# A change to a kernel

A Trainium2 kernel in raw Bass. Each change is traced through the code before it is run; then its result is given, and at the end why.

## The inputs

From the reference program:

~~~python
D_MODEL = 2048
BATCH = 1
SEQ = 256
DEPTH = 2
GRID_W = 64
N_MIXERS = 2
HEAD_DIM = 128
A_HEADS = 16
A_KV_HEADS = 4
ROPE_THETA = 10000.0
A_Q_BLOCK = 128
A_QKV_WIDTH = (A_HEADS + 2 * A_KV_HEADS) * HEAD_DIM
B_GROUPS = ((128, 1), (512, 4), (2048, 16))
B_HEADS_PER_GROUP = 8
B_Q_BLOCK = 64
B_WIDTH = len(B_GROUPS) * B_HEADS_PER_GROUP * HEAD_DIM
B_QKV_WIDTH = 3 * B_WIDTH
REL_BUCKETS = 32
REL_MAX_DISTANCE = 1024
D_FF = 5632
CONV_WIDTH = 3
EPS = 1e-6
NEG_INF = -1e30
N_A_LAYERS = (DEPTH + 1) // 2
N_B_LAYERS = DEPTH // 2
N_MIXERS_2 = 4
GROUP_WIDTH = D_MODEL // N_MIXERS_2
MIX_WIDTH = N_MIXERS_2 * GROUP_WIDTH
N_HEADS = GROUP_WIDTH // HEAD_DIM
Q_BLOCK = 128
RMS_EPS = 1e-6
NEG_INF_2 = -1e30
CMP_LEN = 32
CMP_STRIDE = 16
CMP_HIDDEN = HEAD_DIM
SEL_LEN = 64
SEL_TOPN = 16
WINDOW = 512
FORCED_BONUS = 1e6
MLA_Q_RANK = 384
MLA_KV_RANK = 128
MLA_NOPE = 128
MLA_ROPE = 64
MLA_V = 128
IN_WIDTH = sum(width for _, width in IN_SPLITS)
_drawn_inputs = setup_inputs
def setup_inputs(seed=0):
    out = dict(first_inputs(seed))
    for name, value in second_inputs(seed + 1).items():
        if name != "x":
            out[name + "_2"] = value
    return out
def setup_inputs(seed=0):
    import zlib
    import numpy as np
    out = dict(_drawn_inputs(seed))
    spreads = {}
    factors = {'a_q_gain': 8.0,
     'a_k_gain': 8.0,
     'mix_norm': 6.259,
     'conv_b': 3.063,
     'post_norm_g_2': 2.674,
     'nsa_cmp_pos_k_2': 55.004,
     'nsa_cmp_pos_v_2': 7.559,
     'mla_q_norm_g_2': 8.0,
     'mla_kv_norm_g_2': 8.0}
    for name, (base, spread) in spreads.items():
        noise = np.random.default_rng([zlib.crc32(name.encode()), seed]).standard_normal(out[name].shape)
        drawn = base * np.exp(spread * noise) if base else spread * noise
        out[name] = jnp.asarray(drawn.astype(out[name].dtype))
    for name, factor in factors.items():
        out[name] = (out[name] * factor).astype(out[name].dtype)
    return out
~~~

## The kernel

This version passes the check below. Parts that the changes do not touch are left out, as marked.

~~~python
from contextlib import ExitStack
import concourse.bass as bass
import numpy as np
from concourse import mybir
F32 = mybir.dt.float32
F32R = mybir.dt.float32r
ALU = mybir.AluOpType
ACT = mybir.ActivationFunctionType
AX_X = mybir.AxisListType.X
P = 128
TB = 2
S = TB * P
# ... lines 13 to 33 left out
    def __init__(self, kind, c0, width, chunk=None):
        self.kind, self.c0, self.width, self.chunk = kind, c0, width, chunk
# ... lines 36 to 50 left out
CHUNKS = 34
M0, R0, F0, O0 = 18, 30, 46, 66
OUT_ORDER = (1, 3, 0, 2)
def chunk_columns():
    cols = [None] * CHUNKS
# ... lines 56 to 111 left out
    c.u0 = 0
    c.stages = 0
    c.sems = ExitStack()
    def sb(name, shape, dt=F32):
        return ctx.enter_context(nc.sbuf_tensor(name, shape, dt))
    c.psum = ctx.enter_context(nc.psum_tensor("bank", [P, 8, 512], F32))
    c.bank = [c.psum[:, i, :] for i in range(8)]
# ... lines 119 to 122 left out
    c.high = [sb(f"high{i}", [P, UNIT], F32R) for i in range(SPLIT)]
# ... lines 124 to 146 left out
    c.ssq = sb("sum_squares", [P, 2, TB, 4])
    c.stat = sb("token_stat", [P, 6, TB])
    c.row = sb("token_row", [P, S])
# ... lines 150 to 164 left out
def split_high(c, act, u):
# ... lines 166 to 171 left out
    act.activation(c.high[u % SPLIT][:, 0:n], c.raw[u % RAW][:, 0:n], ACT.Copy).then_inc(c.w_high, 1)
def split_low(c, dve, u):
# ... lines 174 to 177 left out
    dve.tensor_tensor(c.low[u % RAW][:, 0:n], c.raw[u % RAW][:, 0:n],
                      c.high[u % SPLIT][:, 0:n].bitcast(F32), ALU.subtract).then_inc(c.w_low, 1)
def split_view(c, u):
    k, n = c.units[u].shape[1], c.units[u].shape[2]
    return [t[:, 0:k * n].rearrange("p (k n) -> p k n", k=k) for t in (c.high[u % SPLIT], c.low[u % RAW])]
# ... lines 183 to 206 left out
        self.eng, self.sem, self.n = eng, sem, 0
# ... lines 208 to 215 left out
    def sb(name, shape, dt=F32):
        return st.enter_context(c.nc.sbuf_tensor(tag + name, shape, dt))
    before, c.sems = c.sems, ExitStack()
# ... lines 219 to 223 left out
    def sem(name):
        sems.append(c.sems.enter_context(c.nc.semaphore(tag + name)))
        return sems[-1]
    st.callback(end)
    return st, sb, sem
def preload(c, sp, pairs):
    if pairs and c.n_preloads:
        sp.wait_ge(c.preloaded, 16 * c.n_preloads)
    for dst, src in pairs:
# ... lines 233 to 237 left out
class Boundary:
    def __init__(self, c, gain_col, late, kind="add"):
        self.c, self.gain_col, self.late, self.kind = c, gain_col, late, kind
        self.n = len(c.boundaries)
# ... lines 242 to 248 stand in the diff
        return self.c.bank[SUM_BANK[g] + t]
    def cols(self, t, g):
        return self.c.x[:, t, g * 512:(g + 1) * 512]
# ... lines 252 to 256 left out
    def take(self, dve, g):
        c = self.c
        dve.wait_ge(c.w_used, self.unit[g] + 1)
        for t in range(TB):
            dve.tensor_tensor(self.cols(t, g), self.bank(g, t), self.cols(t, g), ALU.add).then_inc(c.x_taken, 1)
    def take_gained(self, dve, g):
        c = self.c
        dve.wait_ge(c.w_used, self.unit[g] + 1)
        for t in range(TB):
            dve.tensor_tensor(self.o[:, t, g * 512:(g + 1) * 512], self.bank(g, t), self.gp[g], ALU.mult).then_inc(c.x_taken, 1)
    def square_sums(self, act, g):
        c = self.c
        act.wait_ge(c.x_taken, self.taken0 + 2 * (g + 1))
        for t in range(TB):
            act.activation(self.bank(g, t), self.bank(g, t), ACT.Square, accum_out=c.ssq[:, 1, t, g:g + 1]).then_inc(c.o_squared, 1)
    def update(self, dve, g):
        c = self.c
        for t in range(TB):
            dve.scalar_tensor_tensor(out=self.cols(t, g), in0=self.o[:, t, g * 512:(g + 1) * 512], scalar=c.stat[:, 5, t:t + 1],
# ... lines 276 to 284 stand in the diff
        dve.wait_ge(c.x_squared, self.squared0 + self.squares_early(g))
# ... lines 286 to 292 stand in the diff
            pe.wait_ge(c.x_loaded[g], 16)
        elif self.kind == "post":
            pe.wait_ge(c.x_updated, 8 * self.posts() + 2 * (g + 1))
        else:
            pe.wait_ge(c.x_taken, self.taken0 + 2 * (g + 1))
# ... lines 298 to 305 left out
        return sum(b.kind in ("post", "end") for b in self.c.boundaries[0:self.n])
    def high(self, act, g):
        c = self.c
        act.wait_ge(c.x_turned, 4 * self.n + g + 1)
        for k in range(4):
            kt = 4 * g + k
            ins = act.activation(c.hh[:, kt, :], self.bank(g, k // 2)[:, k % 2 * S:(k % 2 + 1) * S], ACT.Copy,
                                 scale=c.gain[:, self.gain_col + kt:self.gain_col + kt + 1])
            if k % 2:
                ins.then_inc(c.h_high, 1)
    def low(self, dve, g):
# ... lines 317 to 323 left out
                                           in1=c.hh[:, kt, :].bitcast(F32), op0=ALU.mult, op1=ALU.subtract)
        ins.then_inc(c.h_low, 1)
    def square(self, act, g):
        c = self.c
        if self.kind == "final":
            act.wait_ge(c.x_scaled, 2 * (g + 1))
        else:
            act.wait_ge(c.h_low, 4 * self.n + g + 1)
        for t in range(TB):
            out = self.bank(g, t)
            if self.kind == "load":
                out = c.y[:, (2 * g + t) * 512:(2 * g + t + 1) * 512]
            elif self.kind == "post":
                out = self.o[:, t, g * 512:(g + 1) * 512]
            act.activation(out, self.cols(t, g), ACT.Square, accum_out=c.ssq[:, 0, t, g:g + 1]).then_inc(c.x_squared, 1)
    def await_chunks(self, pe, kt):
        pe.wait_ge(self.c.h_low, 4 * self.n + kt // 4 + 1)
    def sums(self, dve, i):
        c = self.c
        q = c.ssq[:, i, :, :]
# ... lines 344 to 350 left out
    def stats(self, dve):
        c = self.c
        dve.wait_ge(c.x_squared, self.squared0 + self.totals()[1])
        if self.kind != "final":
            self.invert(dve, self.sums(dve, 0), 1.0 / D, c.stat[:, 1, :]).then_inc(c.r_inverted, 1)
            return
        after, ahead = self.sums(dve, 0), self.sums(dve, 1)
# ... lines 358 to 361 left out
    def root(self, act):
        c = self.c
        act.wait_ge(c.r_inverted, self.inverted0 + self.totals()[2])
        if self.kind == "final":
            act.activation(c.stat[:, 5, :], c.stat[:, 2, :], ACT.Sqrt)
        act.activation(c.stat[:, 4, :], c.stat[:, 1, :], ACT.Sqrt).then_inc(c.r_rooted, 1)
# ... lines 368 to 371 left out
    def make_row(self, pe):
        c = self.c
        pe.wait_ge(c.r_rooted, self.n + 1)
        pe.wait_ge(c.x_squared, self.squared0 + self.totals()[1])
# ... lines 376 to 379 left out
    def take_row(self, act):
        c = self.c
        act.wait_ge(c.row_made, self.rows() + 1)
        act.activation(c.row[:, :], c.bank[0][:, 0:S], ACT.Copy).then_inc(c.row_ready, 1)
# ... lines 384 to 387 left out
    def enter_pe(self, pe, s):
        if self.kind == "post":
# ... lines 390 to 392 left out
            elif s < 3:
                self.turn(pe, s + 1)
            elif s == 4:
# ... lines 396 to 402 stand in the diff
            if s == 0:
                self.square_sums(act, 3)
                self.root_sums(act)
                self.high(act, 0)
                self.high(act, 1)
            elif s == 1:
                self.high(act, 2)
                self.square(act, 0)
                self.square(act, 1)
            elif s == 2:
                self.high(act, 3)
                self.square(act, 2)
                self.square(act, 3)
            elif s == 3:
                self.root(act)
# ... lines 418 to 443 stand in the diff
                self.take_gained(dve, 3)
                self.invert_sums(dve)
                self.update(dve, 0)
# ... lines 447 to 451 left out
            elif s < 3:
                self.low(dve, s + 1)
            elif s == 3:
                self.stats(dve)
            return
        if s == 0:
# ... lines 458 to 466 stand in the diff
        dve.wait_ge(c.o_squared, 8 * (self.posts() + 1))
        self.invert(dve, self.sums(dve, 1), 1.0 / D, c.stat[:, 2, :]).then_inc(c.o_inverted, 1)
# ... lines 469 to 473 left out
class Tables:
# ... lines 475 to 485 left out
    def load(self, sp):
# ... lines 487 to 501 left out
        for layer in range(2):
            for chunk, at in enumerate(chunk_columns()):
                if chunk % 2 == 0:
                    row = layer * CHUNKS + chunk
                    sp.dma_start(self.bias_rows[row:row + 2, :],
# ... lines 507 to 513 left out
    def turn(self, pe, k):
        c, bank = self.c, self.c.bank[7]
# ... lines 516 to 520 left out
        elif k < 3:
# ... lines 522 to 534 left out
    def take(self, dve, k):
        c, bank = self.c, self.c.bank[7]
        dve.wait_ge(self.turned, k + 1)
        if k == 0:
            for i in range(2):
                dve.tensor_copy(c.small[i][:, :], bank[:, i * P:i * P + 68])
            rows = bank[:, 2 * P:2 * P + 2 * CHUNKS].rearrange("p (l k) -> p l k", l=2)
            dve.tensor_scalar(c.bcol[:, :, 0:8], rows[:, :, 0:8], P ** -0.5, None, ALU.mult).then_inc(self.taken, 1)
            dve.tensor_copy(c.bcol[:, :, 8:CHUNKS], rows[:, :, 8:CHUNKS]).then_inc(self.taken, 1)
        elif k < 3:
            dve.tensor_copy(c.conv[k - 1][:, :, :],
                            bank[:, 0:8 * FFC].rearrange("p (a k) -> p a k", a=4)).then_inc(self.taken, 2)
        else:
            dve.tensor_copy(self.rows[:, k - 3, :], bank[0:B_HEADS, :]).then_inc(self.taken, 1)
def skew_row(c, act, scratch, row):
    act.wait_ge(c.stored, 16)
    skewed = bass.AP(scratch[1].tensor, row * SKEW, [[2 * S + 1, P], [1, 2 * S]])
    act.dma_start(skewed, scratch[0][row:row + 1, :].broadcast_to([P, 2 * S])).then_inc(c.skewed, 16)
# ... lines 553 to 564 left out
    return act.activation(dst, src, ACT.Copy, scale=factor)
class Side:
    def __init__(self, wait=0, lag=2):
        self.wait, self.lag = wait, lag
        self.before, self.scalar, self.vector, self.jobs = None, {}, {}, {}
def qkv_product(c, consts, n_groups, per_group, take, loads, make_side):
    st, sb, sem = stage(c)
    u0 = c.u0
    n = n_groups * per_group
    bound = Boundary(c, GAIN_MIX, (), "load")
    with st:
# ... lines 576 to 588 left out
        def take_group(dve, g):
            dve.wait_ge(c.w_used, u0 + (g + 1) * per_group)
            bound.await_root(dve)
            for t in range(TB):
                take(dve, g, c.bank[4 + 2 * (g % 2) + t], t, bound).then_inc(taken, 1)
        @block.sync
        def _(sp):
# ... lines 596 to 602 left out
            sp.dma_start(gain_rows[GAIN_END:GAIN_END + KT, :],
                         c.w["final_norm"].rearrange("(k p) -> k p", p=P)).then_inc(g_loaded, 16)
# ... lines 605 to 716 left out
def out_product(c, per_group, bound=None):
    st, sb, sem = stage(c)
    u0 = c.u0
# ... lines 720 to 722 left out
    with st:
# ... lines 724 to 731 left out
        def _(act):
            split_high(c, act, u0 + 1)
            for j in range(n):
                if bound and group_before(j, 1) is not None:
                    bound.high(act, group_before(j, 1))
                if bound and group_before(j, 2) is not None:
                    bound.square(act, group_before(j, 2))
# ... lines 739 to 741 left out
        def _(dve):
            def take(g):
                dve.wait_ge(c.w_used, u0 + (g + 1) * per_group)
                for t in range(TB):
                    cols = c.x[:, t, g * 512:(g + 1) * 512]
                    dve.tensor_tensor(cols, c.bank[SUM_BANK[g] + t], cols, ALU.add)
            split_low(c, dve, u0 + 1)
            for j in range(n):
                g = group_before(j, 0)
                if g is not None:
                    if bound:
                        bound.take(dve, g)
                    else:
                        take(g)
                if j < n - 1:
                    split_low(c, dve, u0 + j + AHEAD)
                if bound and group_before(j, 1) is not None:
                    bound.low(dve, group_before(j, 1))
            if not bound:
                take(3)
        @block.tensor
        def _(pe):
            for g in range(4):
                for q in range(per_group):
                    j = g * per_group + q
                    if bound and group_before(j, 1) is not None:
# ... lines 768 to 779 left out
def ffn(c, layer, enter, leave, scratch=None):
    st, sb, sem = stage(c)
    with st:
# ... lines 783 to 788 left out
        parts = []
        u = c.u0
        for part in FFN_PARTS:
            parts.append((u, (0 if not parts else parts[-1][1] + parts[-1][2]), part // 2, 4 * len(parts)))
# ... lines 793 to 799 left out
        def up_banks(n0):
            return slice(0, 4) if n0 % 2 else slice(4, 8)
        def down_bank(g, t):
# ... lines 803 to 819 stand in the diff
                par = n0 % 2
                for q in range(4):
                    ch = (q // 2) * FFC + 2 * (s0 + n0) + q % 2
                    act.activation(cv[:, par, q, :], v[:, par, q, :], ACT.Identity, bias=taps[:, 3, ch:ch + 1],
                                   scale=taps[:, 1, ch:ch + 1]).then_inc(centred, 1)
            def after(j, u0, s0, n0):
# ... lines 826 to 828 left out
                elif j == 1:
                    act.wait_ge(summed, s0 + n0 + 1)
                    centre(n0, s0)
                elif j == 2:
# ... lines 833 to 835 left out
                elif j == 3:
                    act.wait_ge(gated, s0 + n0 + 1)
                    act.activation(c.yh[:, 2 * n0:2 * n0 + 2, :], sg[:, n0 % 2, :, :], ACT.Copy).then_inc(rounded, 1)
            def leave_scalar(act, j):
                final = leave.kind == "final"
                if j in (1, 2, 4):
# ... lines 842 to 849 stand in the diff
            for u0, s0, slabs, g0 in parts:
                for j in range(4):
                    split_high(c, act, u0 + j + AHEAD)
                    if not g0:
                        enter.enter_act(act, j)
# ... lines 855 to 869 left out
            if scratch:
                for row in range(sum(p[2] for p in parts), B_GROUPS * B_HEADS):
                    skew_row(c, act, scratch, row)
        @block.vector
        def _(dve):
            def after(j, u0, s0, n0):
                par = n0 % 2
                if j == 0:
                    dve.wait_ge(copied, s0 + n0 + 1)
                    dve.tensor_tensor(v[:, par, :, :], c.psum[:, up_banks(n0), 0:S], cv[:, par, :, :], ALU.add).then_inc(added, 1)
                    enter.await_row(dve)
                    dve.wait_ge(added, s0 + n0 + 1)
                    dve.tensor_tensor(v[:, par, :, :], v[:, par, :, :], c.row[:, :].unsqueeze(1).broadcast_to([P, 4, S]),
                                      ALU.mult).then_inc(summed, 1)
                elif j == 1:
# ... lines 885 to 896 left out
                elif j == 2:
                    dve.wait_ge(silu, s0 + n0 + 1)
                    dve.tensor_tensor(sg[:, par, :, :], cv[:, par, 0:2, :], cv[:, par, 2:4, :], ALU.mult).then_inc(gated, 1)
                elif j == 3:
# ... lines 901 to 904 left out
            def take(u0, slabs, g):
                dve.wait_ge(c.w_used, u0 + 4 * slabs + final_unit(slabs, g) + 1)
                for t in range(TB):
                    cols = c.x[:, t, g * 512:(g + 1) * 512]
                    dve.tensor_tensor(cols, down_bank(g, t)[:, :], cols, ALU.add).then_inc(taken, 1)
            def leave_vector(dve, j):
                if j in (-1, 0, 3):
# ... lines 912 to 921 stand in the diff
                for j in range(4):
                    if not g0:
                        enter.enter_dve(dve, j)
                    split_low(c, dve, u0 + j + AHEAD)
                    if j < 2 and last:
                        take(*last, 2 + j)
# ... lines 928 to 934 left out
                for j in range(2 * slabs):
# ... lines 936 to 938 left out
                    if g0 < 8:
                        for g in range(2):
                            if j == final_unit(slabs, g):
                                take(u0, slabs, g)
# ... lines 943 to 946 left out
        def _(pe):
            def slab(u0, s0, n0, g0):
                if s0 + n0 == 1:
                    enter.await_row(pe)
# ... lines 951 to 954 left out
                for q in range(4):
                    u = u0 + 4 * n0 + q
                    if s0 + n0 == 0:
                        enter.enter_pe(pe, q)
                        enter.await_chunks(pe, q // 2 * 8 + 7)
# ... lines 960 to 962 left out
            def down(u0, s0, slabs, g0):
                for j, (g, k0) in enumerate(down_order(2 * slabs, g0 == 8)):
                    if j % slabs == 0:
                        pe.wait_ge(added, s0 + slabs - 1 + j // slabs)
                    if g0 == 8 and j - slabs in (1, 2, 4):
                        leave.turn(pe, j - slabs - 1 - (j - slabs) // 4)
# ... lines 969 to 979 left out
            for u0, s0, slabs, g0 in parts:
# ... lines 981 to 983 left out
    c.u0 = u
def turn_stage(c, jobs):
    st, sb, sem = stage(c)
# ... lines 987 to 1002 left out
def attention(c, units, joint=False, make_tables=None):
    st, sb, sem = stage(c)
# ... lines 1005 to 1008 left out
    with st:
        prob = sb("prob", [P, 2, ns, TB, S])
        prob_t = sb("prob_t", [P, 2, ns, TB, S])
# ... lines 1012 to 1033 left out
        def _(pe):
            def scores(n):
                for s, seg in enumerate(units[n]["segs"]):
# ... lines 1037 to 1039 left out
                    for qb in range(TB):
                        pairs = seg["score"](qb)
# ... lines 1042 to 1157 left out
        def _(act):
            def exps(n):
                b = n % 2
                for s, seg in enumerate(units[n]["segs"]):
# ... lines 1162 to 1166 left out
                    for qb in range(TB):
                        pr = prob[:, b, s, qb, 0:seg["keys"]]
                        ins = act.activation(pr, pr, ACT.Exp, bias=neg[:, b, r, qb:qb + 1],
                                             accum_out=tot[:, b, s, qb:qb + 1])
# ... lines 1171 to 1180 left out
            def high(n):
                for s in range(nout):
                    act.wait_ge(gated, n * nout + s + 1)
                    act.activation(c.yh[:, units[n]["out"][s], :], out[:, s, :], ACT.Copy).then_inc(rounded, 1)
# ... lines 1185 to 1191 left out
def mixer_a(c, consts, scratch, leave):
    nh = A_HEADS + A_KV
    with ExitStack() as outer:
# ... lines 1195 to 1197 left out
        gains = rb("rope_gain", [P, 2, P])
# ... lines 1199 to 1201 left out
        def take(dve, g, bank, t, bound):
            return dve.tensor_scalar(qkv[:, t, g * 512:(g + 1) * 512], bank[:, :], bound.per_token(dve, t), None, ALU.mult)
        def pair(ap, i):
            return ap.rearrange("p (a b f) -> p a b f", a=2, b=2)[:, :, i, :]
        def make_side(sb, sem, taken, bound):
# ... lines 1207 to 1209 left out
            square = sb("square", [P, P])
# ... lines 1211 to 1222 left out
            def rms(g):
                def work(act):
                    act.wait_ge(taken, 2 * (g + 1))
                    for t in range(TB):
                        for h in range(4):
                            a0 = (4 * g + h) * P
                            act.activation(square[:, :], qkv[:, t, a0:a0 + P], ACT.Square,
                                           accum_out=stat[:, 0, t, g, h:h + 1]).then_inc(summed, 1)
# ... lines 1231 to 1281 left out
class MixerB:
# ... lines 1283 to 1286 left out
        self.bias, self.prob, self.prob_t = sb("bias", [P, TB, 512]), sb("prob", [P, TB, 512]), sb("prob_t", [P, 1024])
# ... lines 1288 to 1293 left out
        self.enter, self.leave, self.u0 = enter, leave, c.u0
        leave.unit = [self.u0 + B_STEPS + 12 + 3 * g + 2 for g in range(4)]
        st, _, sem = stage(c)
# ... lines 1297 to 1375 left out
    def pe_roots(self, pe, s):
        c = self.c
        if s == 5:
            self.enter.await_row(pe)
# ... lines 1380 to 1382 left out
    def pe_project(self, pe, s):
        c = self.c
        m, q = b_unit(s)
        g, kind = m % 9 // 3, m % 3
# ... lines 1387 to 1389 left out
        if m == 0:
            self.enter.await_chunks(pe, 8 * q + 7)
# ... lines 1392 to 1491 left out
    def act_heads(self, act, s):
        c = self.c
        for n in self.heads_at(s, 2):
# ... lines 1495 to 1497 left out
            act.activation(self.prob_t[:, :].rearrange("p (b n) -> p b n", b=2), c.psum[:, 2:4, :], ACT.Copy).then_inc(self.copied, 1)
# ... lines 1499 to 1529 left out
    def dve_evict(self, dve, s, m):
        c = self.c
        g, kind = m % 9 // 3, m % 3
        bank, slot = 4 + 2 * (m % 2), self.slot(m)
# ... lines 1534 to 1539 left out
        if kind == 2:
# ... lines 1541 to 1543 left out
            root = self.split_root if g else c.stat[:, 4, :]
# ... lines 1545 to 1555 left out
        row = self.split_row if self.splits(m) else c.row
        if m == 0:
            self.enter.await_row(dve)
            dve.tensor_copy(self.split_row[:, :].rearrange("p (b n) -> p n b", b=2),
                            c.row[:, :].rearrange("p (n b) -> p n b", b=2)).then_inc(self.roots_taken, 1)
# ... lines 1561 to 1599 left out
    def dve_sums(self, dve, s):
        c = self.c
        before = self.out_step(s - 1)
# ... lines 1603 to 1605 left out
        if half == 0:
            dve.wait_ge(c.w_used, self.u0 + s)
            for t in range(TB):
                cols = c.x[:, t, cg * 512:(cg + 1) * 512]
                dve.tensor_tensor(cols, c.bank[4 + 2 * (cg % 2) + t], cols, ALU.add).then_inc(self.added, 1)
# ... lines 1611 to 1614 left out
def broadcast_row(sp, dst, row, sem):
    sp.dma_start(dst, row.unsqueeze(0).broadcast_to([P, row.shape[0]])).then_inc(sem, 16)
class Head:
    def __init__(self, kind, head, first, last, score, value, mask, score_at, turn_at, weight=None):
        self.kind, self.head, self.first, self.last = kind, head, first, last
# ... lines 1620 to 1628 left out
class Hybrid:
# ... lines 1630 to 1637 left out
        self.prob, self.prob_t, self.a = sb("prob", [P, 2, 384]), sb("prob_t", [P, 2, 384]), sb("a", [P, 2, 384])
        self.out = sb("out", [P, 2, S])
        self.top, self.neg, self.tot, self.rec = (sb(n, [P, 2, TB]) for n in ("top", "neg", "tot", "rec"))
        self.row = [sb(f"row{i}", [P, 524]) for i in range(2)]
# ... lines 1642 to 1662 left out
        (self.nsa_q, self.nsa_k), (self.mla_q, self.mla_k) = self.set
# ... lines 1664 to 1671 left out
    def make_heads(self):
        heads = []
        strict, causal = self.strict, self.causal
        nsa_q, nsa_k, mla_q, mla_k = self.nsa_q, self.nsa_k, self.mla_q, self.mla_k
        def q(t, h, qb):
            return t[:, h, qb * P:(qb + 1) * P]
        for h in range(H2):
            for b in range(3):
                at = M0 - 1 + 3 * h + b
                w = self.branch[:, :, 3 * h + (b + 1) % 3]
                if b < 2:
                    v0 = (128, 384)[b]
                    heads.append(Head("soft", h, b == 0, False,
                                      lambda qb, nk, h=h, b=b: [(q(nsa_q, h, qb), nsa_k[:, b, 0:nk])],
                                      lambda kb, v0=v0: self.va[:, kb, v0:v0 + P], causal, at, at + 2, w))
                else:
                    heads.append(Head("cmp", h, False, True,
                                      lambda qb, nk, h=h: [(q(nsa_q, h, qb), self.kc_t[:, :])],
# ... lines 1690 to 1697 left out
        for h in range(H2):
            at = R0 + 11 + 2 * h
            heads.append(Head("stick", 2 * H2 + h, True, True,
                              lambda qb, nk, h=h: [(q(nsa_q, h, qb), nsa_k[:, h, 0:nk])],
# ... lines 1702 to 1728 left out
    def gains(self):
        flat = self.stage[:, :, :].rearrange("p t n -> p (t n)")
        tmp = self.tmp[:, :, :, :].rearrange("p a b n -> p (a b n)")
        return [flat[:, 0:512], flat[:, 512:1024], tmp[:, 0:512], tmp[:, 512:1024]]
    def run(self, layer, enter, leave):
        c = self.c
        self.layer, self.enter, self.leave = layer, enter, leave
        self.u0, self.small = c.u0, c.small[layer]
        leave.unit = [self.u0 + O0 + j for j in (6, 7, 14, 15)]
# ... lines 1738 to 1744 stand in the diff
                sem(x) for x in ("parked", "restored", "tables_in", "w1_in0", "w1_in1", "mla_in", "row_in0"))
            (self.row_in1, self.gains_in, self.final_in, self.halved, self.added, self.ranked, self.placed) = (
                sem(x) for x in ("row_in1", "gains_in", "final_in", "halved", "added", "ranked", "placed"))
# ... lines 1748 to 1776 left out
    def sync(self, sp):
# ... lines 1778 to 1782 left out
                 (self.causal[:, :], self.consts["causal"]),
                 (self.fb[:, :], w["fox_forget_bias_2"][layer].unsqueeze(0).broadcast_to([P, H2])),
                 (self.w2[:, 0, :], w["nsa_cmp_w2_k_2"][layer]), (self.w2[:, 1, :], w["nsa_cmp_w2_v_2"][layer])]
# ... lines 1786 to 1796 stand in the diff
                    sp.wait_ge(c.x_updated, 8)
                sp.dma_start(parked, c.x[:, :, :]).then_inc(self.parked, 16)
            if s in (3, 6):
                i = (s - 3) // 3
                src = w[("nsa_cmp_w1_k_2", "nsa_cmp_w1_v_2")[i]][layer].rearrange("(j d) m -> d j m", d=P)
                sp.dma_start(self.w1[i], src).then_inc((self.w1_in0, self.w1_in1)[i], 16)
            for r, n in enumerate(self.toks):
# ... lines 1804 to 1811 stand in the diff
            load_unit(c, sp, self.u0 + s + RAW)
            if s == 18:
                sp.wait_ge(self.product, 2)
                for k in range(3):
# ... lines 1816 to 1818 left out
                    for dst, cols in ((self.w_uq[k][:, 0:H2 * P].rearrange("p (h n) -> p h n", h=H2), slice(0, P)),
                                      (flat, slice(P, P + 64)), (turned[:, :, 0:32], slice(P + 32, P + 64)),
                                      (turned[:, :, 32:64], slice(P, P + 32))):
                        sp.dma_start(dst, src[:, :, cols]).then_inc(self.mla_in, 16)
                sp.dma_start(self.w_ukv, w["mla_w_ukv_2"][layer]).then_inc(self.mla_in, 16)
            if s == O0 + 2:
                sp.wait_ge(self.placed, 2 * len(self.chans))
                for g in range(4):
                    broadcast_row(sp, self.leave.gp[g], w["post_norm_g_2"][layer, g * 512:(g + 1) * 512], self.gains_in)
# ... lines 1828 to 1831 left out
    def tensor(self, pe):
        c = self.c
        for s in range(O0 + KT):
            self.enter.enter_pe(pe, s)
# ... lines 1836 to 1842 left out
    def pe_project(self, pe, s):
# ... lines 1844 to 1849 left out
        if n == 0:
            self.enter.await_chunks(pe, 4 * q)
# ... lines 1852 to 1886 left out
    def pe_heads(self, pe, s):
        c = self.c
        for it in self.heads:
            b = it.n % 2
            if it.turn_at == s:
# ... lines 1892 to 1899 left out
                else:
                    for block in range(3):
                        ins = pe.transpose(bank[:, block * P:(block + 1) * P],
                                           self.prob[:, b, block * P:(block + 1) * P], c.ident[:, :])
                ins.then_inc(self.turned, 1)
        for it in self.heads:
            b = it.n % 2
            if it.value_at == s:
# ... lines 1908 to 1913 left out
                if it.kind == "cmp":
                    ins = pe.matmul(half, it.value(0), self.prob_t[0:N_CMP, b, 0:S], start=it.first, stop=it.last,
                                    skip_group_check=True)
                else:
                    pe.matmul(half, it.value(0), self.prob_t[:, b, 0:S], start=it.first, stop=False,
                              skip_group_check=True)
                    ins = pe.matmul(half[:, P:S], it.value(1), self.prob_t[:, b, 2 * P:3 * P], start=False,
                                    stop=it.last, skip_group_check=True)
                ins.then_inc(self.valued, 1)
        for it in self.heads:
            if it.score_at == s:
# ... lines 1925 to 1930 left out
                for qb in range(TB):
                    at, nk = it.span(qb)
                    pairs = it.score(qb, nk)
                    for i, (lhs, rhs) in enumerate(pairs):
                        ins = pe.matmul(c.bank[0][:, at:at + nk], lhs, rhs, start=i == 0, stop=i == len(pairs) - 1)
# ... lines 1936 to 1950 left out
    def pe_jobs(self, pe, s):
        c, bank = self.c, self.c.bank[3]
        def begin(n):
            if n >= 1:
                pe.wait_ge(self.jobs_taken, n)
        def heads_turned(first):
            for i in range(2):
                for t in range(TB):
                    ins = pe.transpose(bank[:, i * S + t * P:i * S + (t + 1) * P],
                                       self.stage[:, t, (first + i) * P:(first + i + 1) * P], c.ident[:, :])
            ins.then_inc(self.jobs, 1)
        def expand(lhs, n):
            for i in range(2):
                for k in range(n):
# ... lines 1965 to 1975 stand in the diff
            if i == 0:
                pe.wait_ge(self.tables_in, 16 * self.n_tables)
            pe.wait_ge(self.hidden, i + 1)
            pe.matmul(bank[0:N_CMP, 0:P], self.hid[:, i, :], self.w2[:, i, :], start=True, stop=True).then_inc(self.jobs, 1)
        if s == 15:
            begin(3)
# ... lines 1982 to 1987 left out
        if s == 16:
            begin(4)
            pe.wait_ge(self.rotated, 3)
            pe.transpose(bank[:, 0:N_CMP], self.comp[:, 0, :], c.ident[0:N_CMP, 0:N_CMP]).then_inc(self.jobs, 1)
        if s in (M0 + 10, M0 + 11):
            begin(s - M0 - 4)
            if s == M0 + 10:
                pe.wait_ge(self.rotated, 4)
            heads_turned(2 * (s - M0 - 10))
        if s == M0 + 12:
            begin(8)
# ... lines 1999 to 2001 left out
        if M0 + 13 <= s < M0 + 19:
            e = s - M0 - 13
            pair = e // 3
            begin(9 + e)
# ... lines 2006 to 2009 left out
            elif e % 3 == 1:
# ... lines 2011 to 2013 left out
        if M0 + 19 <= s < M0 + 21:
            t = s - M0 - 19
            begin(15 + t)
# ... lines 2017 to 2019 left out
        if s == F0 + 10:
            begin(17)
# ... lines 2022 to 2027 left out
    def scalar(self, act):
# ... lines 2029 to 2031 left out
        for s in range(O0 + KT):
            n = self.item_before(s)
            chan = n is not None and HYBRID_ITEMS[n].kind == "chan"
            if chan:
                self.act_halves(act, s, n)
            self.enter.enter_act(act, s)
# ... lines 2038 to 2046 left out
        bank = 4 + 2 * (n % 2)
# ... lines 2048 to 2052 left out
    def act_place(self, act, n):
# ... lines 2054 to 2057 left out
        for k in range(2):
            act.activation(dst[:, k, :], self.tmp[:, n % 2, k, :], ACT.Identity if self.gate_part(n) is None else ACT.Silu,
                           bias=self.c.bcol[:, self.layer, it.chunk + k:it.chunk + k + 1],
                           scale=self.scale_of(it)).then_inc(self.placed, 1)
    def scale_of(self, it):
        return P ** -0.5 if it.chunk < 8 else 1.0
    def act_jobs(self, act, s):
        c, bank = self.c, self.c.bank[3]
        def take(n, dst, src, scale):
# ... lines 2067 to 2076 stand in the diff
            take(4, self.kc_t[:, :], bank[:, 0:N_CMP], 1.0)
        if s in (M0 + 10, M0 + 11):
            k = 2 * (s - M0 - 10)
            act.wait_ge(self.jobs, s - M0 - 3)
            for i in range(2):
                ins = act.activation(self.lat_t[:, k + i, :], pairs[:, i, :], ACT.Copy,
                                     scale=self.small[:, 64 + k + i:65 + k + i])
            ins.then_inc(self.jobs_taken, 1)
        if s == M0 + 12:
            take(8, self.kr_t[:, :], bank[:, 0:S], 1.0)
        if M0 + 13 <= s < M0 + 19:
            e = s - M0 - 13
            h = 2 * (e // 3)
            if e % 3 == 0:
                take(9 + e, self.mla_q[:, h:h + 2, :], pairs, 192 ** -0.5)
            elif e % 3 == 2:
                take(9 + e, self.mla_k[:, h:h + 2, :], pairs, 1.0)
        if M0 + 19 <= s < M0 + 21:
            t = s - M0 - 19
            take(15 + t, self.vb[:, t, 0:512], bank[:, :], 1.0)
        if s == F0 + 10:
            take(17, self.ck[:, :], bank[0:H2, 0:S], -1.0)
    def act_heads(self, act, s):
        c = self.c
        for it in self.heads:
            if it.turn_at == s:
# ... lines 2103 to 2107 left out
                act.activation(self.prob_t[0:k, b, 0:w], c.bank[1][0:k, 0:w], ACT.Copy).then_inc(self.copied, 1)
        for it in self.heads:
            b = it.n % 2
            if it.score_at == s and it.kind != "stick":
                act.wait_ge(self.masked, it.n + 1)
                for qb in range(TB):
                    at, nk = it.span(qb)
                    pr = self.prob[:, b, at:at + nk]
                    ins = act.activation(pr, pr, ACT.Exp, bias=self.neg[:, b, qb:qb + 1],
                                         accum_out=self.tot[:, b, qb:qb + 1])
                ins.then_inc(self.exped, 1)
            if it.kind == "stick" and it.score_at == s:
                act.wait_ge(self.masked, it.n + 1)
                self.act_chain.link(act.activation(self.a[:, b, :], self.prob[:, b, :], ACT.Abs))
                self.act_chain.link(act.activation(self.a[:, b, :], self.a[:, b, :], ACT.Exp, scale=-1.0))
            if it.kind == "stick" and it.score_at + 1 == s:
                act.activation(self.a[:, b, :], self.a[:, b, :], ACT.Ln, bias=1.0).then_inc(self.logged, 1)
            if it.kind == "stick" and it.score_at + 2 == s:
                act.wait_ge(self.summed, it.head - 2 * H2 + 1)
                act.activation(self.prob[:, b, :], self.prob[:, b, :], ACT.Exp).then_inc(self.powered, 1)
# ... lines 2128 to 2132 left out
    def act_other(self, act, s):
# ... lines 2134 to 2141 left out
        for g in range(3):
            if s == O0 + (8, 9, 15)[g]:
                self.leave.square_sums(act, g)
# ... lines 2145 to 2157 left out
    def destination(self, n):
# ... lines 2159 to 2164 left out
        if self.gate_part(n) is not None:
            return self.gate_part(n)
        buffer, h = {11: (self.nsa_q, 0), 12: (self.nsa_k, 0), 13: (self.nsa_q, 2), 14: (self.nsa_k, 2),
                     19: (self.mla_q, 0), 20: (self.mla_k, 0), 21: (self.mla_q, 2), 22: (self.mla_k, 2)}[n]
        return buffer[:, h:h + 2, :]
    def vector(self, dve):
        c = self.c
        chain = Chain(dve, self.own)
# ... lines 2173 to 2180 stand in the diff
            n = self.item_before(s)
            if n is not None:
                self.dve_evict(dve, s, n)
# ... lines 2184 to 2191 left out
    def dve_evict(self, dve, s, n):
        c, it = self.c, HYBRID_ITEMS[n]
        bank = 4 + 2 * (n % 2)
        if it.kind == "tok":
# ... lines 2196 to 2198 left out
            if r == 0:
                self.enter.await_root(dve)
            for t in range(TB):
                dve.scalar_tensor_tensor(out=dst[:, t, :], in0=c.bank[bank + t][:, 0:it.width], scalar=self.enter.per_token(dve, t),
                                         in1=self.row[r % 2][:, 0:it.width], op0=ALU.mult, op1=ALU.add).then_inc(self.taken, 1)
        else:
# ... lines 2205 to 2207 left out
            if i == 0:
                self.enter.await_row(dve)
            dve.wait_ge(self.taken, 2 * (n + 1))
            dve.tensor_tensor(tmp, tmp, c.row[:, :].unsqueeze(1).broadcast_to([P, 2, S]), ALU.mult).then_inc(self.ranked, 1)
    def dve_take(self, dve, j):
        for g in range(3):
            if j == (7, 8, 15)[g]:
                dve.wait_ge(self.gains_in, 64)
                self.leave.take_gained(dve, g)
    def dve_scores(self, dve, chain, s):
        c = self.c
        for it in self.heads:
            b = it.n % 2
            if it.score_at == s:
# ... lines 2222 to 2224 left out
                if it.kind == "stick":
                    dve.tensor_copy(self.prob[:, b, :], c.bank[0][:, 0:384]).then_inc(self.masked, 1)
                    continue
                for qb in range(TB):
                    at, nk = it.span(qb)
                    mask = self.cmask[:, 0, qb, :] if it.kind == "cmp" else it.mask[:, at:at + nk]
                    ins = dve.tensor_tensor_reduce(self.prob[:, b, at:at + nk], c.bank[0][:, at:at + nk], mask, 1.0, -3e38,
# ... lines 2232 to 2234 left out
    def dve_weights(self, dve, chain, s):
        for it in self.heads:
            b = it.n % 2
            if it.kind == "stick" and it.score_at + 2 == s:
# ... lines 2239 to 2241 left out
                chain.link(dve.scalar_tensor_tensor(out=a, in0=self.prob[:, b, :], scalar=0.0, in1=a, op0=ALU.max, op1=ALU.add))
# ... lines 2243 to 2249 left out
                dve.tensor_tensor(self.prob[:, b, :], self.prob[:, b, :], a, ALU.subtract).then_inc(self.summed, 1)
            if it.kind == "stick" and it.score_at + 3 == s:
                dve.wait_ge(self.powered, it.head - 2 * H2 + 1)
                dve.tensor_tensor(self.prob[:, b, :], self.prob[:, b, :], self.strict[:, :], ALU.mult).then_inc(self.weighted, 1)
# ... lines 2254 to 2290 left out
        c, bank = self.c, self.c.bank[3]
# ... lines 2292 to 2362 left out
    def sb(name, shape, dt=F32):
        return outer.enter_context(c.nc.sbuf_tensor(f"{tag}_{name}", shape, dt))
# ... lines 2365 to 2378 left out
def post_stage(c, layer, o):
    st, sb, sem = stage(c)
    with st:
# ... lines 2382 to 2390 left out
        def _(act):
            for t in range(TB):
                if t:
                    act.wait_ge(squared, t)
                act.activation(sq[:, :], o[:, t, :], ACT.Square, accum_out=stat[:, 0, t:t + 1]).then_inc(squared, 1)
# ... lines 2396 to 2410 left out
    st, sb, sem = stage(c)
# ... lines 2412 to 2456 left out
def constants():
# ... lines 2458 to 2473 left out
    rows, cols = tables(t // 64, 32), tables(t % 64, 32)
# ... lines 2475 to 2515 left out
~~~

## The check

Each version is built for the chip and then run in the instruction-level simulator with its race detector on. The run must end, and the outputs must be finite and agree with the reference within bounds. A version can fail by a data race, a semaphore race, a deadlock, NaN or inf, wrong values, a read of memory that it has not written, or a refusal by the build. The simulator fills memory that was never written with NaN and refuses most reads of bytes that still belong to an earlier tile.

## Change 1, to the kernel above

~~~diff
--- before.py
+++ after.py
@@ -242,7 +242,7 @@
         self.taken0, self.squared0, self.inverted0 = (sum(v) for v in zip((0, 0, 0), *[b.totals() for b in c.boundaries]))
         c.boundaries.append(self)
         self.unit = [None] * 4
-        self.fg, self.gp, self.o = [None] * 4, [None] * 4, None
+        self.fg, self.gp, self.o, self.waste = [None] * 4, [None] * 4, None, None
     def totals(self):
         return (0 if self.kind == "load" else 8, 16 if self.kind == "final" else 8, 2 if self.kind == "final" else 1)
     def bank(self, g, t):
@@ -276,9 +276,11 @@
                                      in1=self.cols(t, g), op0=ALU.mult, op1=ALU.add).then_inc(c.x_updated, 1)
     def square_early(self, act, g):
         c = self.c
-        act.wait_ge(c.h_low, 4 * self.n + g + 1)
+        act.wait_ge(c.x_taken, self.taken0 + 2 * (g + 1))
+        if g:
+            act.wait_ge(c.x_squared, self.squared0 + 2 * g)
         for t in range(TB):
-            act.activation(self.bank(g, t), self.cols(t, g), ACT.Square, accum_out=c.ssq[:, 1, t, g:g + 1]).then_inc(c.x_squared, 1)
+            act.activation(self.waste[t], self.cols(t, g), ACT.Square, accum_out=c.ssq[:, 1, t, g:g + 1]).then_inc(c.x_squared, 1)
     def scale(self, dve, g):
         c = self.c
         dve.wait_ge(c.x_turned, 4 * self.n + g + 1)
@@ -286,7 +288,7 @@
         for t in range(TB):
             dve.tensor_tensor(self.cols(t, g), self.cols(t, g), self.fg[g], ALU.mult).then_inc(c.x_scaled, 1)
     def squares_early(self, g):
-        return (2, 4, 8, 14)[g]
+        return 2 * (g + 1)
     def turn(self, pe, g):
         c = self.c
         if self.kind == "load":
@@ -396,7 +398,7 @@
                 self.make_row(pe)
         elif s == 1:
             self.turn(pe, 3)
-        elif s == 3:
+        elif s == (5 if self.kind == "final" else 3):
             self.make_row(pe)
     def enter_act(self, act, s):
         if self.kind == "post":
@@ -418,26 +420,32 @@
             elif s == 4:
                 self.take_row(act)
             return
-        final = self.kind == "final"
-        if s == 0 and final:
-            self.square(act, 2)
-        if s == 1:
-            self.high(act, 3)
-            if final:
+        if self.kind == "final":
+            if s == 1:
                 self.square_early(act, 3)
-            else:
+                self.high(act, 3)
+            elif s == 2:
+                self.square(act, 0)
+                self.square(act, 1)
+            elif s == 3:
+                self.square(act, 2)
                 self.square(act, 3)
-        if s == 2:
-            if final:
-                self.square(act, 3)
-            self.root(act)
-        if s == 3:
-            self.take_row(act)
-            if final:
+            elif s == 4:
+                self.root(act)
+            elif s == 5:
+                self.take_row(act)
                 c = self.c
                 act.wait_ge(c.x_squared, self.squared0 + 16)
                 for t in range(TB):
                     act.activation(c.x[:, t, :], c.x[:, t, :], ACT.Copy, scale=c.stat[:, 5, t:t + 1]).then_inc(c.x_whole, 1)
+            return
+        if s == 1:
+            self.high(act, 3)
+            self.square(act, 3)
+        if s == 2:
+            self.root(act)
+        if s == 3:
+            self.take_row(act)
     def enter_dve(self, dve, s):
         if self.kind == "post":
             if s == 0:
@@ -458,9 +466,10 @@
             self.take(dve, 3)
         if s == 1:
             self.low(dve, 3)
-        if s == 2:
-            if self.kind == "final":
-                self.scale(dve, 3)
+        if self.kind == "final" and s in (1, 2):
+            self.scale(dve, 2 * s - 2)
+            self.scale(dve, 2 * s - 1)
+        if s == (4 if self.kind == "final" else 2):
             self.stats(dve)
     def invert_sums(self, dve):
         c = self.c
@@ -803,17 +812,12 @@
             return c.bank[SUM_BANK[g] + t]
         u0, _, slabs, _ = parts[-1]
         leave.unit = [u0 + 4 * slabs + final_unit(slabs, g, True) for g in range(4)]
-        fg = sb("final_gain", [P, 3 * 512]) if leave.kind == "final" else None
-        fg_loaded = sem("final_gain_loaded") if leave.kind == "final" else None
-        if fg is not None:
-            leave.fg[0:3] = [fg[:, g * 512:(g + 1) * 512] for g in range(3)]
+        leave.waste = [v[:, 0, 2 * t:2 * t + 2, :].rearrange("p a n -> p (a n)") for t in range(TB)]
         @block.sync
         def _(sp):
             for u0, s0, slabs, _ in parts:
                 for j in range(6 * slabs):
                     load_unit(c, sp, u0 + j + RAW)
-                if fg is not None and u0 == parts[0][0]:
-                    broadcast_row(sp, fg[:, :], c.w["final_norm"][0:3 * 512], fg_loaded)
         @block.scalar
         def _(act):
             def centre(n0, s0):
@@ -842,8 +846,6 @@
                     leave.high(act, j - 1 - j // 4)
                 if final and j in (2, 3, 5):
                     leave.square_early(act, j - 2 - j // 5)
-                if final and j in (4, 5):
-                    leave.square(act, j - 4)
                 if not final and j in (3, 4, 5):
                     leave.square(act, j - 3)
             split_high(c, act, parts[0][0] + 1)
@@ -912,10 +914,6 @@
                     leave.take(dve, min(j + 1, 2))
                 if j in (1, 2, 4):
                     leave.low(dve, j - 1 - j // 4)
-                if leave.kind == "final" and j >= 3:
-                    if j == 3:
-                        dve.wait_ge(fg_loaded, 16)
-                    leave.scale(dve, j - 3)
             last = None
             split_low(c, dve, parts[0][0] + 1)
             for u0, s0, slabs, g0 in parts:
@@ -1738,7 +1736,8 @@
         leave.gp, leave.o = self.gains(), self.o
         enter.o = self.o
         if enter.kind == "final":
-            enter.fg[3] = self.row[1][:, 0:512]
+            enter.fg = self.gains()
+            enter.waste = [self.prob_t[:, :, :].rearrange("p b n -> p (b n)")[:, 0:512], self.prob[:, :, :].rearrange("p b n -> p (b n)")[:, 0:512]]
         st, _, sem = stage(c)
         with st:
             (self.parked, self.restored, self.tables_in, self.w1_in0, self.w1_in1, self.mla_in, self.row_in0) = (
@@ -1786,11 +1785,12 @@
         self.n_tables = len(small)
         for s in range(O0 + KT):
             if s == 0 and self.enter.kind == "final":
-                broadcast_row(sp, self.enter.fg[3], w["final_norm"][3 * 512:4 * 512], self.final_in)
+                for g in range(4):
+                    broadcast_row(sp, self.enter.fg[g], w["final_norm"][g * 512:(g + 1) * 512], self.final_in)
             if s == 1:
                 for dst, src in small:
                     sp.dma_start(dst, src).then_inc(self.tables_in, 16)
-            if s == (3 if self.enter.kind == "final" else 2):
+            if s == (5 if self.enter.kind == "final" else 2):
                 if self.enter.kind == "final":
                     sp.wait_ge(c.x_whole, 2)
                 else:
@@ -1804,8 +1804,6 @@
                 if s == max(1, self.first[n] - 2):
                     if r >= 2:
                         sp.wait_ge(self.taken, 2 * (self.toks[r - 2] + 1))
-                    if r == 1 and self.enter.kind == "final":
-                        sp.wait_ge(c.x_scaled, 8)
                     it = HYBRID_ITEMS[n]
                     broadcast_row(sp, self.row[r % 2][:, 0:it.width], w["b_in_2"][layer, it.c0:it.c0 + it.width],
                                   (self.row_in0, self.row_in1)[r % 2])
@@ -1965,11 +1963,11 @@
                     ins = pe.matmul(bank[:, i * S:(i + 1) * S], lhs(i, k), self.lat_t[:, k if n == 3 else 3, :],
                                     start=k == 0, stop=k == n - 1)
             ins.then_inc(self.jobs, 1)
-        if s in (6, 7):
-            begin(s - 6)
-            if s == 6:
+        if s in (10, 11):
+            begin(s - 10)
+            if s == 10:
                 pe.wait_ge(self.rotated, 1)
-            heads_turned(2 * (s - 6))
+            heads_turned(2 * (s - 10))
         if s in (14, 18):
             i = (s - 14) // 4
             begin(2 + 3 * i)
@@ -2067,10 +2065,10 @@
             act.wait_ge(self.jobs, n + 1)
             act.activation(dst, src, ACT.Copy, scale=scale).then_inc(self.jobs_taken, 1)
         pairs = bank.rearrange("p (h n) -> p h n", h=2)
-        if s in (6, 7):
-            h = 2 * (s - 6)
+        if s in (10, 11):
+            h = 2 * (s - 10)
             act.wait_ge(self.parked, 16)
-            take(s - 6, self.nsa_q[:, h:h + 2, :], pairs, P ** -0.5)
+            take(s - 10, self.nsa_q[:, h:h + 2, :], pairs, P ** -0.5)
         if s == 15:
             take(3, self.nsa_k[:, 0:2, :], pairs, 1.0)
         if s == 16:
@@ -2173,8 +2171,8 @@
         self.enter.enter_dve(dve, 0)
         split_low(c, dve, self.u0 + 1)
         for s in range(O0 + KT):
-            if s == 2 and self.enter.kind == "final":
-                dve.wait_ge(self.final_in, 16)
+            if s == 1 and self.enter.kind == "final":
+                dve.wait_ge(self.final_in, 64)
             if s:
                 self.enter.enter_dve(dve, s)
             self.dve_weights(dve, chain, s)
~~~

### Trace

**Step 1. Hunks in order.**
- `__init__`: adds attribute `waste`.
- `square_early`: waits `x_taken` instead of `h_low`, waits `x_squared` for g>0, and writes `self.waste[t]` instead of `self.bank(g, t)`.
- `squares_early`: (2,4,8,14) becomes 2,4,6,8.
- `enter_pe`: the final `make_row` (bank 0) moves from s=3 to s=5.
- `enter_act`: final has its own schedule: early square 3 and `high(3)` at s=1, `square` 0,1 at s=2, `square` 2,3 at s=3, root at 4, row and x scaling at 5.
- `enter_dve`: final `scale` 0,1 at s=1 and 2,3 at s=2; `stats` at s=4.
- `ffn`: drops `fg`, its DMA and semaphore; `waste` is views of `v[:, 0]`; drops `square` 0,1 and the scales.
- `Hybrid.run`: `fg = self.gains()` (stage, tmp); `waste` in `prob_t`, `prob`.
- `sync`: four gain DMAs on `final_in`; parking at s=5; the row-1 `x_scaled` wait goes.
- `pe_jobs`, `act_jobs`: nsa_q turns move from 6,7 to 10,11.
- `vector`: waits `final_in` 64 at s=1.

**Step 2. `x_squared` counts.** Final totals 16. Early squares give 2 per group, g=0,1,2 in `ffn` at j=2,3,5 and g=3 at Hybrid s=1, so the counts are 2,4,6,8. `square` then adds 8. All increments come from ACT in that order. `scale(g)` waits squared0+2(g+1): 2, 4, 6, 8. These agree; `stats` waits 16, also reached.

**Step 3. Could the new placement deadlock?** DVE s=0 takes group 3; ACT s=1 early-squares it; PE s=1 turns group 3, and ACT `high(3)` follows. DVE s=1 scales 0,1 (needs turns 1,2 and `x_squared` 4); s=2 scales 2,3 (needs turn 4 and `x_squared` 8). ACT s=2 needs `x_scaled` 4, s=3 needs 8. DVE stats at s=4 need 16; ACT root at 4 follows; PE `make_row` at 5 needs the root; ACT takes the row at 5. No printed wait points backward.

**Step 4. `waste` in `ffn`.** `v[:, 0, 2*t:2*t+2, :]` is 2×256 = 512 columns, equal to `cols`. Could a conv step still read `v`? The `x_taken` that ACT waits for follows `take`, which waits `w_used` of group g's last down unit. That unit multiplies `c.yh`, itself made from `sg` after `gated`, which follows the conv that reads `v`. For the last part the chain covers every slab. Between groups, `act.wait_ge(c.x_squared, self.squared0 + 2 * g)` orders the rewrites of the same `waste`. Closed on the printed chain.

**Step 5. `waste` and gains in Hybrid.** `prob_t` and `prob` are [P,2,384], flattened to 768, of which 512 are used. The first head is scored at M0-1 = 17, so s=1 use is early enough for the heads. Gains occupy `stage` and `tmp`, 4×512 columns, written by four DMAs of 16 each; `dve.wait_ge(c.final_in...)`, printed as `self.final_in, 64`, is a full count and so shows all data landed. Tok eviction comes after `await_root`, which follows `stats` and therefore the scales that read the gains. Row 1 no longer holds a gain, so its removed `x_scaled` wait has nothing to protect.

**Step 6. Where does the moved `square` write?** Its body is not in the diff. `out = self.bank(g, t)`; only "load" substitutes `c.y` and only "post" substitutes `self.o`. Final therefore still writes `c.bank[SUM_BANK[g] + t]`, for g=0,1 at Hybrid s=2 and g=2,3 at s=3. Previously groups 0 and 1 were squared inside `ffn` at j=4,5; the hunk moved them past the start of the Hybrid projection. Question: are those banks free at s=2,3?

**Step 7. Which banks is the projection using?** `dve_evict` reads item n from `bank = 4 + 2 * (n % 2)`, plus t: item 0 is in banks 4 and 5. `pe_project` for n=0 has `self.enter.await_chunks(pe, 4 * q)`, so item 0 consumes chunk groups q in turn, and its q=0 unit needs only group 0. Eviction of item 0 cannot precede `await_root`, hence cannot precede `root`, now at ACT s=4, which needs `x_squared` 16, i.e. all eight squares. So the partial or complete sums of item 0 sit in banks 4,5 through all moved squares, or are being written while they run.

**Step 8. Does `SUM_BANK` include 4,5?** Its definition is left out. The printed use bounds it: in `ffn`'s last part, `leave.turn(0)` and `turn(1)` go to bank(0,·), bank(1,·) at j-slabs = 1 and 2 while groups 2,3 are still unfinished, and the removed `square(act, 0)`, `square(act, 1)` at j=4,5 wrote those banks too, before group 3 was taken at the next stage's s=0. For the earlier version to pass, the four groups need separate pairs. Four pairs in eight banks fill all eight, so some g has banks 4,5. The old kernel squared 2 and 3 during Hybrid s=0 and s=2, which points to groups 2,3 lying in 0..3 and groups 0,1 in 4..7. The `ffn` entry agrees: `turn(pe, 3)` for group 3 runs while `up_banks(0)` is banks 4..7.

**Step 9. Is anything ordering the two?** `square` waits only `x_scaled` 2(g+1). That traces to `x_turned` and `x_squared`, i.e. to PE's turns, not to a projection matmul. On the PE side, item 0's printed waits are `h_low` counts from DVE, which say nothing about ACT's `square`. For g=0: ACT writes a 512-column Square into bank 4 while PE's q=1..3 matmuls accumulate into bank 4. PE's unit q=3 needs `h_low` of group 3, and neither DVE's `low(3)` nor anything before it waits for ACT's squares at s=2. Nothing separates them. The page on PSUM states that TensorE writing and ScalarE writing one bank × quadrant at once raises a collision, and that ScalarE's write does not change the accumulate bits; even with no overlap, squares would replace the sums and later matmuls would add to them.

**Step 10. Remaining places.** `make_row` at s=5 waits `x_squared` 16, so bank 0 is clear of squares. nsa_q turns at 10,11 use bank 3; the job indices s-10 keep begin(0), begin(1), and the next job at 14 begins 2. Parking at s=5 waits `x_whole` 2, made by ACT at s=5. None alters step 9.

**Step 11. Weighing.** The conflict exists on every schedule: two engines write banks 4,5 without a wait between. The race detector should meet it before any value comparison; wrong values would be the second symptom. The residual doubt is `SUM_BANK`, which is unseen, though its use forces the overlap. The forecast is a race in PSUM between ACT `square` and the first Hybrid projection.

Verdict before the run: it fails with a data race (chance of passing: 12 in 100).

### Result

The version failed with a data race.

~~~text
PsumBankConflict: PSUM bank conflict (core 0): Activation WRITE(bank) and the earlier PE WRITE(bank) both use PSUM bank 4, partitions 0-31, and nothing orders them: the earlier instruction is PE instruction #12539 and engine Activation is only synchronized with PE instructions through #12503.
Prior Instruction I-21417 :  PE Matmult out=[dt.float32@bank_set+2048:[[4096, 128], [1, 512]]] in=[dt.float32r@high0_set+1536:[[2048, 128], [1, 512]], dt.float32r@h_set+5888:[[8192, 128], [1, 128]]] start_tensor_calc=False stop_tensor_calc=False tile_size=(128, 128) tile_position=(0, 0) 
Current Instruction I-19893 : ACT Activation wait:S[x_scaled]>=2 out=[dt.float32@bank_set+2048:[[4096, 128], [1, 512]], dt.float32@sum_squares_set:[[16, 128], [1, 1]]] in=[dt.float32@x_set:[[4096, 128], [1, 512]], 0, 1, 0] func=ActivationFunctionType.Square  update:S[x_squared]++1
~~~

## Trying a fix

Step 9 found it: Activation's `x_scaled` 2 Square writes bank 4, where PE #12539 accumulates; Activation knows PE only through #12503. `square` must send final's output to `self.waste[t]`, and an `x_squared` wait must order each reuse of that buffer.

~~~diff
--- before.py
+++ after.py
@@ -330,4 +330,5 @@
         if self.kind == "final":
             act.wait_ge(c.x_scaled, 2 * (g + 1))
+            act.wait_ge(c.x_squared, self.squared0 + 8 + 2 * g)
         else:
             act.wait_ge(c.h_low, 4 * self.n + g + 1)
@@ -338,4 +339,6 @@
             elif self.kind == "post":
                 out = self.o[:, t, g * 512:(g + 1) * 512]
+            elif self.kind == "final":
+                out = self.waste[t]
             act.activation(out, self.cols(t, g), ACT.Square, accum_out=c.ssq[:, 0, t, g:g + 1]).then_inc(c.x_squared, 1)
     def await_chunks(self, pe, kt):
~~~

No final square touches PSUM any more. The new wait asks for 8, 10, 12 and 14 counts above `squared0`, all made earlier by ACT, so it cannot deadlock, and it orders every rewrite of `prob_t` and `prob` by the squares. The heads start at step 17, after the wait for 16. The remaining risk is a second fault around the moved row, parking or turns, whose surroundings are partly left out; a pass is likely. Chance of passing: 80 in 100.

The patched version passed the check.

The run confirms that the two hunks together let the change pass; the patched version was not run on a chip. The patch cures the fault: the squares keep their new steps and go to SBUF scratch, so nothing the change set out to do is given up. The `x_squared` wait was not run without the other hunk, nor left out, so its need is not proven by a run.

## Why change 1 failed

The rule is in the Trainium skill's page "PSUM — Partial Sum Buffer": a TensorE write and a ScalarE write that overlap in one bank and quadrant in time raise `PSUM_COLLISION`, so the fault is one that a chip can meet. Without overlap, Square results would still replace sums of item 0 that are not yet evicted.

In the passing kernel `square(act, 0)` and `square(act, 1)` stood in `ffn`, before the projection; what held PE back there is not printed.

The trace in hindsight. The forecast was right. Steps 6 to 9 decided it: the destination left at `self.bank(g, t)`, item 0 in banks 4 and 5, and no wait between ACT and the projection.

Step 8 inferred `SUM_BANK` from its use, since the definition is left out; the message's bank 4 for group 0 settles that doubt for this group. Step 4 closed its conv question partly on left-out lines. The run of the patched version, which leaves that `waste` as it was, reports no race there. The replaced sums of step 9 were not seen in a run, since the race stopped the failing version first.

To carry over. When an instruction is moved, check its unchanged scratch output as well as its inputs: a PSUM bank that was idle in the old place may be accumulating in the new one.
